# A change to a kernel

A Trainium2 kernel in raw Bass. Each change is traced through the code before it is run; then its result is given, and at the end why.

## The inputs

From the reference program:

~~~python
D_MODEL = 1024
BATCH = 1
SEQ = 1024
DEPTH = 1
N_MLA_HEADS = 4
MLA_NOPE_DIM = 64
MLA_ROPE_DIM = 32
MLA_QK_DIM = MLA_NOPE_DIM + MLA_ROPE_DIM
MLA_V_DIM = 64
MLA_Q_RANK = 384
MLA_KV_RANK = 256
MLA_WIDTH = N_MLA_HEADS * MLA_V_DIM
N_FOX_HEADS = 4
FOX_HEAD_DIM = 64
FOX_WIDTH = N_FOX_HEADS * FOX_HEAD_DIM
FOX_FORGET_BIAS_INIT = 3.0
S5_GROUPS = 16
S5_GROUP_CH = 16
S5_STATE = 64
S5_WIDTH = S5_GROUPS * S5_GROUP_CH
N_BRANCHES = 3
BRANCH_WIDTH = 256
D_FF = 2816
CONV_WIDTH = 3
Q_BLOCK = 128
ROPE_THETA = 10000.0
NORM_EPS = 1e-6
NEG_INF = -1e30
IN_WIDTHS = (MLA_Q_RANK, MLA_KV_RANK, MLA_ROPE_DIM,
             FOX_WIDTH, FOX_WIDTH, FOX_WIDTH, N_FOX_HEADS,
             S5_WIDTH, N_BRANCHES * D_MODEL)
D_IN = sum(IN_WIDTHS)
kernel_name = "hybrid_mla_fox_s5_gated_trunk"
~~~

The reference program's inputs, by name, type and shape:

~~~text
x: float32 [1, 1024, 1024]
positions: int32 [1, 1024]
attn_norm_g: float32 [1, 1024]
w_in: float32 [1, 1024, 4772]
q_lat_norm_g: float32 [1, 384]
w_uq: float32 [1, 384, 4, 96]
kv_lat_norm_g: float32 [1, 256]
w_ukv: float32 [1, 256, 4, 128]
mla_q_norm_g: float32 [1, 96]
mla_k_norm_g: float32 [1, 96]
fox_q_norm_g: float32 [1, 64]
fox_k_norm_g: float32 [1, 64]
fox_f_bias: float32 [1, 4]
s5_lambda_re: float32 [1, 16, 64]
s5_lambda_im: float32 [1, 16, 64]
s5_b_re: float32 [1, 16, 64, 16]
s5_b_im: float32 [1, 16, 64, 16]
s5_c_re: float32 [1, 16, 16, 64]
s5_c_im: float32 [1, 16, 16, 64]
s5_d: float32 [1, 16, 16]
s5_log_step: float32 [1, 16]
s5_w_glu: float32 [1, 256, 256]
s5_b_glu: float32 [1, 256]
w_branch: float32 [1, 3, 256, 1024]
w_out: float32 [1, 1024, 1024]
ffn_norm_g: float32 [1, 1024]
w_up: float32 [1, 1024, 5632]
ffn_conv_w: float32 [1, 3, 5632]
w_down: float32 [1, 2816, 1024]
~~~

## The kernel

This version passes the check below. Parts that the changes do not touch are left out, as marked.

~~~python
from contextlib import ExitStack
import math
import numpy as np
import concourse.bass as bass
from concourse import mybir
F32 = mybir.dt.float32
F32R = mybir.dt.float32r
BF16 = mybir.dt.bfloat16
I32 = mybir.dt.int32
ALU = mybir.AluOpType
ACT = mybir.ActivationFunctionType
AX = mybir.AxisListType
P = 128
T, D, KD = 1024, 1024, 8
TT = T // P
BANK = 512
# ... lines 17 to 24 left out
FF, CONV = 2816, 3
# ... lines 26 to 35 left out
class Chain:
    def __init__(self, sem):
        self.sem, self.n = sem, 0
    def on(self, eng, base=None):
        self.eng, self.base = eng, base
        return self
    def __call__(self, ins):
        ins.then_inc(self.sem, 1)
        self.n += 1
        self.eng.wait_ge(self.sem, self.n if self.base is None else self.base + self.n)
# ... lines 46 to 60 left out
def setup(nc, ctx, ins):
    m = Memory()
    m.nc, m.ctx, m.ins = nc, ctx, ins
# ... lines 64 to 68 left out
    def sem(name):
        m.held.append(m.held_by.enter_context(nc.semaphore(name)))
        return m.held[-1]
    m.held = []
    scope()
    m.scope, m.sem = scope, sem
# ... lines 75 to 81 left out
    def split_in_f(name, off, n):
        return nc.alloc_sbuf_tensor_at(name, [P, n], F32R, offset=f_at + 4 * off)[:]
    m.plain_in_r, m.split_in_f = plain_in_r, split_in_f
# ... lines 85 to 103 left out
    m.scr_act = nc.dram_tensor("scr_act", (FF // P, P, T), F32, kind="Internal").ap()
# ... lines 105 to 108 left out
class NormAndTurn:
    def __init__(self, m, tag, gain, squares_to, scaled_to):
        self.m, self.gain, self.squares_to, self.scaled_to = m, gain, squares_to, scaled_to
        self.rows = cols(m.F, 0, TT, D)
        self.sq_done, self.ms_done, self.rstd_done, self.scaled, self.turned, self.hi_done, self.done = (
            m.sem(f"{tag}_{n}") for n in ("sq", "ms", "rstd", "scaled", "turned", "hi", "lo"))
# ... lines 115 to 156 left out
def stage_load_norm_project(m):
    nc = m.nc
    vec_in, row_in, vec_turned, vec_done, const = (m.sem(n) for n in ("vec_in", "row_in", "vec_turned", "vec_done", "const"))
    nrm = NormAndTurn(m, "attn", m.g_attn, lambda i: cols(m.R, 30720, D), cols(m.F, 0, TT, D))
    x_in = [m.sem(f"x_in{i}") for i in range(TT)]
# ... lines 162 to 173 left out
    raw_in = [m.sem(f"pw_in{i}") for i in range(2)]
    w_hi_done, w_lo_done, prod, out_act, out_dve = (m.sem(n) for n in ("pw_hi", "pw_lo", "p_prod", "p_act", "p_dve"))
    spill = m.spill = m.sem("spill")
    lat_ssq, lat_expo, lat_rstd = m.stat[:, 24:40], m.stat[:, 40:56], m.statb[:, 0:2 * TT]
    lat_parts = ((0, Q_RANK), (Q_RANK, Q_RANK + KV_RANK))
    lat_sq, lat_ms, lat_rstd_done, lat_normed = (m.sem(f"p_lat_{n}") for n in ("sq", "ms", "rstd", "normed"))
    w_src = m.ins["w_in"][0].rearrange("(k p) n -> p k n", p=P)
# ... lines 181 to 190 left out
    def copied(n):
        return sum(len(pieces(i // TT, i % TT)) for i in range(n % 2, n + 1, 2))
    m.gate_fill = GateFill(m, GATE_PLAN)
    with nc.Block() as block:
# ... lines 195 to 223 left out
        def _(pool):
            m.pool_step.on(pool)
            m.pool_step(nc.gpsimd.memset(m.ident[:], 0.0))
            m.pool_step(nc.gpsimd.affine_select(out=m.ident[:], in_=m.ident[:], compare_op=ALU.not_equal, fill=1.0,
                                                base=0, pattern=[[-1, P]], channel_multiplier=1))
            m.pool_step(nc.gpsimd.tensor_copy(m.identb[:], m.ident[:]))
            m.pool_step(nc.gpsimd.memset(m.maskb[:], 0.0))
            nc.gpsimd.affine_select(out=m.maskb[:], in_=m.maskb[:], compare_op=ALU.is_ge, fill=NEG,
                                    base=0, pattern=[[-1, P]], channel_multiplier=1).then_inc(const, 1)
# ... lines 233 to 282 left out
        def _(act):
# ... lines 284 to 319 left out
            for n in range(tiles):
                if n == 4:
                    nrm.hi(act, range(KD + 4, 2 * KD))
                if n % 2 == 0:
                    act.wait_ge(prod, n + 1)
                    for to, first, width in pieces(n // TT, n % TT):
                        nc.scalar.activation(to, m.ps[:, 4 + n % 4, first:first + width], ACT.Copy).then_inc(out_act, 1)
# ... lines 327 to 333 left out
        def _(dve):
# ... lines 335 to 360 left out
            for n in range(tiles):
                if n == 4:
                    nrm.lo(dve, range(KD + 4, 2 * KD))
                if n % 2 == 1:
                    dve.wait_ge(prod, n + 1)
                    for to, first, width in pieces(n // TT, n % TT):
                        nc.vector.tensor_copy(to, m.ps[:, 4 + n % 4, first:first + width]).then_inc(out_dve, 1)
# ... lines 368 to 381 left out
class GateFill:
    PER_HALF = 3 * KD
    def __init__(self, m, plan):
# ... lines 385 to 387 left out
        at = 2 * KD * T
# ... lines 389 to 392 left out
        self.w_in, self.hi, self.lo, self.half_mm, self.out, self.stored = (
            m.lasting_sem(f"gate_{n}") for n in ("w_in", "hi", "lo", "mm", "out", "stored"))
        self.at = {"pe": 0, "act": 0}
        self.copied = self.split = self.loaded = self.saved = 0
        self.w_src = m.ins["w_in"][0].rearrange("(k p) n -> p k n", p=P)
    def load(self, sp):
        u, self.loaded = self.loaded, self.loaded + 1
        if u < self.count:
# ... lines 401 to 403 left out
            sp.dma_start(self.raw, self.w_src[:, :, C_G + n * D + d * P:C_G + n * D + (d + 1) * P]).then_inc(self.w_in, 16)
    def sync(self, sp, units):
        for _ in range(units):
            u, self.saved = self.saved, self.saved + 1
            self.load(sp)
            for half in range(2):
                sp.wait_ge(self.out, 2 * u + half + 1)
                sp.dma_start(self.m.scr_gate[u][:, half * BANK:(half + 1) * BANK], self.stage).then_inc(self.stored, 16)
    def all_stored(self, eng):
        eng.wait_ge(self.stored, 32 * self.count)
    def tensor(self, pe, n):
        m, nc = self.m, self.m.nc
        for i in range(self.at["pe"], self.at["pe"] + n):
            half, j = divmod(i, self.PER_HALF)
            u, h = divmod(half, 2)
            k, which = divmod(j, 3)
# ... lines 420 to 424 left out
            w = (self.w_hi, self.w_hi, self.w_lo)[which][u % 2]
            src = (m.h_hi, m.h_lo, m.h_hi)[which]
            mm = nc.tensor.matmul(m.ps[:, self.banks[half], :], w[:, k, :], src[:, k, h * BANK:(h + 1) * BANK], start=(j == 0), stop=(j == self.PER_HALF - 1))
# ... lines 428 to 441 left out
    def split_hi(self, act, u):
        if u < self.count:
            act.wait_ge(self.w_in, 16 * (u + 1))
# ... lines 445 to 450 left out
    def copy_out(self, act):
        act.wait_ge(self.half_mm, self.copied + 1)
        if self.copied:
            act.wait_ge(self.stored, 16 * self.copied)
# ... lines 455 to 476 left out
assert sum(ATT_FILL) == UNIT
# ... lines 478 to 481 left out
PAIRS = TT // 2
def value_halves(vv, h):
    hi = slice(VD * (h % 2), VD * (h % 2) + VD)
    lo = slice(VD - VD * (h % 2), 2 * VD - VD * (h % 2))
    return vv[h][:, :, hi], vv[h][:, :, lo]
class Attention:
    def __init__(self, m, tag, kd, q_of, k_of, vv, q_t, k_t, p_buf, pt, osum, branch, ready, fill):
        self.m, self.kd, self.q_of, self.k_of, self.vv, self.q_t, self.k_t = m, kd, q_of, k_of, vv, q_t, k_t
        self.p_buf, self.pt, self.osum, self.branch, self.ready, self.fill = p_buf, pt, osum, branch, ready, fill
        (self.scores, self.negmax, self.exped, self.recip, self.normed, self.turned, self.hi, self.lo, self.pv,
         self.o_low, self.o_sum, self.o_hi, self.o_lo) = (m.sem(f"{tag}_{n}") for n in (
             "scores", "negmax", "exp", "recip", "norm", "turned", "hi", "lo", "pv", "o_low", "o_sum", "o_hi", "o_lo"))
        self.nmax, self.rsum, self.rinv = m.stat[:, 0:2], m.stat[:, 2:4], m.stat[:, 4:6]
        self.S = [m.ps[:, 2 * i:2 * i + 2, :].rearrange("p b n -> p (b n)") for i in range(2)]
# ... lines 496 to 501 left out
        self.at = {f: n for n, f in enumerate(fills)}
    def turned_in(self, s):
        h, i = divmod(s, TT)
        which = {3: ("q", h + 1, 0), 5: ("q", h + 1, 1), 6: ("k", h + 1, 0), 7: ("k", h + 1, 1)}
        return [which[i]] if i in which and h + 1 < H else []
    def qk_fills(self, s):
        return [self.at[x] for x in self.turned_in(s)]
    def fills_of(self, what, n):
        return [f for f, x in enumerate(self.fills) if x[:2] == (what, n)]
    def turn(self, pe, f):
# ... lines 512 to 519 left out
        else:
            what, h, half = x
            src = self.q_of if what == "q" else self.k_of
            for j in range(4):
                tr = nc.tensor.transpose(bank[0:self.kd, j * P:(j + 1) * P], src(h, 4 * half + j), m.ident[:])
        tr.then_inc(self.turned, 1)
    def score(self, pe, s):
# ... lines 527 to 532 left out
        S = self.S[s % 2]
        for a in range(0, keys, BANK):
            b = min(keys, a + BANK)
            for n, (x, y) in enumerate(((0, 0), (0, 1), (1, 0))):
                nc.tensor.matmul(S[:, a:b], self.q_t[x][0:kd, i * P:(i + 1) * P], self.k_t[y][0:kd, a:b], start=(n == 0),
                                 stop=(n == 2 and b < keys))
        nc.tensor.matmul(S[:, keys - P:keys], m.identb[:], m.maskb[:], start=False, stop=True).then_inc(self.scores, 1)
# ... lines 540 to 547 left out
        at = (p % 2) * 2 * P
# ... lines 549 to 565 left out
    def tensor(self, pe):
        self.ready(pe)
        for what, n in zip("qk", OPENING):
            for f in self.fills_of(what, 0):
# ... lines 570 to 594 left out
    def place(self, f):
        x = self.fills[f]
        if x[0] == "p":
            _, s, a, n = x
            slot = (s % TT) % 3
            return [self.pt[e][:, a:a + n, slot, :] for e in range(2)], self.m.ps[:, 4 + f % 2, 0:n * P].rearrange("p (j q) -> p j q", q=P)
        what, h, half = x
        to = self.q_t if what == "q" else self.k_t
        return [t[0:self.kd, half * BANK:(half + 1) * BANK] for t in to], self.m.ps[0:self.kd, 4 + f % 2, :]
    def split_hi(self, act, f):
# ... lines 605 to 613 left out
        (hi, _), src = self.place(f)
        self.m.nc.scalar.activation(hi, src, ACT.Copy).then_inc(self.hi, 1)
    def exponent(self, act, s):
# ... lines 617 to 623 left out
        self.m.nc.scalar.activation(self.p_buf[b][:, 0:keys], self.S[b][:, 0:keys], ACT.Exp, bias=self.nmax[:, b:b + 1],
# ... lines 625 to 642 left out
    def scalar(self, act):
        for what in "qk":
            for f in self.fills_of(what, 0):
# ... lines 646 to 668 left out
    def maximum(self, dve, s):
# ... lines 670 to 673 left out
        self.m.nc.vector.tensor_reduce(self.nmax[:, b:b + 1], self.S[b][:, 0:keys], AX.X, ALU.max, negate=True).then_inc(self.negmax, 1)
# ... lines 675 to 681 left out
    def split_lo(self, dve, f):
        (hi, lo), src = self.place(f)
        dve.wait_ge(self.hi, f + 1)
        self.m.nc.vector.tensor_tensor(lo, src, f32(hi), ALU.subtract).then_inc(self.lo, 1)
# ... lines 686 to 696 left out
    def vector(self, dve):
        for what in "qk":
            for f in self.fills_of(what, 0):
# ... lines 700 to 724 left out
def stage_fox(m):
# ... lines 726 to 741 left out
    pt = [cols(m.split_in_f(f"fox_pt{i}", 6272 + i * 3 * T, 3 * T), 0, TT, 3, P) for i in range(2)]
# ... lines 743 to 745 left out
    sq_done, ms_done, rstd_done, const, z_done, e_done, log_done, sum_done, v_hi, prep = (
        m.sem(f"fox_{n}") for n in ("sq", "ms", "rstd", "const", "z", "e", "log", "sum", "v_hi", "prep"))
# ... lines 748 to 754 left out
    with nc.Block() as block:
# ... lines 756 to 759 left out
        def _(pool):
# ... lines 761 to 764 left out
            nc.gpsimd.affine_select(out=upper, in_=ones, compare_op=ALU.is_ge, fill=0.0, base=0,
# ... lines 766 to 782 left out
        def _(pe):
# ... lines 784 to 788 left out
            fill.tensor(pe, (FOX_PREP - 1) * UNIT - sum(OPENING))
# ... lines 790 to 850 left out
def stage_mla(m):
# ... lines 852 to 856 left out
    lat_hi = cols(m.split_in_f("mla_lat_hi", 7168, 5 * T), 0, 5, T)
    lat_lo = [block(i) for i in (0, 4, 5, 6, 1)]
    w_raw = [cols(m.F, 15360, 3, H * QK)] + [cols(m.F, at, 1, H * 2 * NOPE) for at in (16512, 6608)]
    w_lo = [cols(m.split_in_f(f"mla_w_lo{i}", at, r * n), 0, r, n) for i, (at, r, n) in enumerate(((15360, 3, H * QK), (16512, 1, 512), (6608, 1, 512)))]
# ... lines 861 to 871 left out
    k_at = m.split_in_f("mla_kt", 10240, 2 * T)
    k_t = [cols(k_at, i * T, T) for i in range(2)]
    pt = [cols(m.split_in_f(f"mla_pt{i}", i * 3 * T, 3 * T), 0, TT, 3, P) for i in range(2)]
# ... lines 875 to 882 left out
    lat_in, w_in, pos_in, const, pos_t, ms_done, rstd_done, ang_done, rope_done, w_hi_done, w_lo_done, filled, lat_hi_done, lat_lo_done, q_prod, kv_prod, q_out, kv_out, k_out, v_hi, prep = (
        m.sem(f"mla_{n}") for n in ("lat_in", "w_in", "pos_in", "const", "pos_t", "ms", "rstd", "ang", "sincos", "w_hi", "w_lo",
                                    "filled", "lat_hi", "lat_lo", "q_prod", "kv_prod", "q_out", "kv_out", "k_out", "v_hi", "prep"))
    pos_t_done, q_sq, k_sq, sq_read = (m.sem(f"mla_{n}") for n in ("pos_t_done", "q_sq", "k_sq", "sq_read"))
# ... lines 887 to 902 left out
    with nc.Block() as body:
        @body.sync
        def _(sp):
# ... lines 906 to 908 left out
            sp.dma_start(w_raw[0], m.ins["w_uq"][0].rearrange("(k p) h d -> p k (h d)", p=P)).then_inc(w_in, 16)
            for r in range(2):
                sp.dma_start(w_raw[1 + r][:, 0, :], m.ins["w_ukv"][0, r * P:(r + 1) * P].rearrange("p h d -> p (h d)")).then_inc(w_in, 16)
# ... lines 912 to 936 left out
        def _(act):
            fill.scalar(act, MLA_FIRST * UNIT)
            for f in range(10):
                act.wait_ge(filled, f + 1)
                nc.scalar.activation(lat_hi[:, f // 2, lat_cut(f)], m.ps[:, f % 4, :], ACT.Copy, scale=lat_gain(f)).then_inc(lat_hi_done, 1)
                if f == 5:
                    act.wait_ge(w_in, 48)
# ... lines 944 to 971 left out
        def _(pe):
# ... lines 973 to 1003 left out
            fill.tensor(pe, MLA_PREP * UNIT - UNIT // 2 - sum(OPENING))
# ... lines 1005 to 1074 left out
def s5(m, past):
# ... lines 1076 to 1096 left out
    at = [16640]
# ... lines 1098 to 1115 left out
    s = {n: m.sem(f"s5_{n}") for n in names}
# ... lines 1117 to 1143 left out
    def gpsimd(pool):
        nc.gpsimd.iota(ki.bitcast(I32), pattern=[[1, 9]], base=0, channel_multiplier=0).then_inc(s["cst"], 1)
        nc.gpsimd.iota(cidx.bitcast(I32), pattern=[[1, NCH]], base=0, channel_multiplier=0).then_inc(s["cst"], 1)
# ... lines 1147 to 1190 left out
        I = m.ident
# ... lines 1192 to 1259 left out
    def vector(dve):
# ... lines 1261 to 1346 left out
        for f in range(4):
            dve.wait_ge(s["k_ps"], f + 1)
            o = kk[:, 4 * f:4 * f + 4, :]
            src = ps[:, f, :].rearrange("p (g n) -> p g n", g=4)
            step(V.tensor_copy(o[:, :, GC:], src[:, :, GC:]))
            TTo(o[:, :, 0:GC], src[:, :, 0:GC], dmat[:, 4 * f:4 * f + 4, :], ALU.add).then_inc(s["k_cp"], 1)
# ... lines 1353 to 1400 left out
def after(eng, sem, value):
    if isinstance(value, int) and value <= 0:
        return
    eng.wait_ge(sem, value)
class UpProjection:
# ... lines 1406 to 1409 left out
    PAIRS = FF // P
    def __init__(self, m):
# ... lines 1412 to 1418 left out
        self.h = {1: own(m.split_in_f("up_b11", 8192, 4 * T), 0), 2: own(m.split_in_f("up_b21", 12288, 4 * T), 0), 6: own(m.R, 16384), 7: own(m.R, 20480), 4: own(m.R, 24576),
# ... lines 1420 to 1422 left out
        self.up = [cols(m.F, i * T, T) for i in range(2)]
        self.conv = [cols(m.F, (2 + i) * T, T) for i in range(2)]
        self.gated = [cols(m.F, (4 + i) * T, T) for i in range(2)]
        self.w_in = [m.sem(f"up_in{i}") for i in range(2)]
        self.hi = {j: m.sem(f"up_w{j}_hi") for j in range(1, 8)}
        self.lo = {j: m.sem(f"up_w{j}_lo") for j in range(1, 8)}
        self.mm = {j: m.sem(f"up_p{j}") for j in range(1, 8)}
        self.s_done = {j: m.sem(f"up_s{j}") for j in (1, 2, 3, 4)}
        (self.p1_out, self.u2_out, self.p7_out, self.u4_out, self.c11, self.c12, self.c21, self.c22, self.scaled_g, self.scaled_v,
         self.mid, self.conv_g, self.conv_v, self.silu, self.gated_done) = (m.sem(f"up_{n}") for n in (
             "p1_out", "u2_out", "p7_out", "u4_out", "c11", "c12", "c21", "c22", "scaled_g", "scaled_v",
             "conv_mid", "conv_g", "conv_v", "silu", "gated"))
        self.stored = [m.sem(f"up_stored{i}") for i in range(2)]
        self.src = m.ins["w_up"][0].rearrange("(h k p) n -> p h k n", p=P, h=2)
# ... lines 1437 to 1439 left out
    def load(self, sp, i):
        for g in range(2):
            at = g * FF + i * P
            sp.dma_start(self.raw[i % 2][:, g], self.src[:, :, :, at:at + P]).then_inc(self.w_in[i % 2], 16)
    def store(self, sp, i):
        sp.wait_ge(self.gated_done, i + 1)
        sp.dma_start(self.m.scr_act[i], self.gated[i % 2]).then_inc(self.stored[i % 2], 16)
# ... lines 1447 to 1449 left out
    def split_hi(self, act, j, i):
        if j in (1, 2, 4):
            act.wait_ge(self.w_in[i % 2], 32 * (i // 2 + 1))
# ... lines 1453 to 1483 left out
        at = 44 * j + g * self.PAIRS + i
# ... lines 1485 to 1501 left out
    def weight_sums_first(self, dve, i):
        V, raw = self.m.nc.vector, self.raw[i % 2]
        dve.wait_ge(self.w_in[i % 2], 32 * (i // 2 + 1))
# ... lines 1505 to 1513 left out
        dve.wait_ge(self.lo[5], i + 1)
        V.tensor_tensor(self.s[0], raw[:, 0, 1], self.s[1], ALU.subtract).then_inc(self.s_done[4], 1)
        dve.wait_ge(self.s_done[4], i + 1)
        dve.wait_ge(self.lo[6], i + 1)
        V.tensor_tensor(self.s[1], raw[:, 0, 0], raw[:, 1, 0], ALU.subtract).then_inc(self.s_done[3], 1)
    def add_c11(self, dve, i):
        dve.wait_ge(self.mm[2], i + 1)
        dve.wait_ge(self.p1_out, i + 1)
        if i:
            dve.wait_ge(self.conv_g, i)
        self.m.nc.vector.tensor_tensor(self.up[0][:, 0:BANK], self.bank("b", i), self.p1, ALU.add).then_inc(self.c11, 1)
    def add_c21(self, dve, i):
        dve.wait_ge(self.mm[4], i + 1)
        dve.wait_ge(self.u2_out, i + 1)
        self.m.nc.vector.tensor_tensor(self.up[1][:, 0:BANK], self.bank("c", i), self.u2, ALU.add).then_inc(self.c21, 1)
    def add_c22(self, dve, i):
        dve.wait_ge(self.p7_out, i + 1)
        dve.wait_ge(self.u4_out, i + 1)
        if i:
            dve.wait_ge(self.conv_v, i)
        self.m.nc.vector.tensor_tensor(self.up[1][:, BANK:], self.u4, self.p7, ALU.add).then_inc(self.c22, 1)
    def convolve(self, dve, g, i):
        up, c = self.up[g], self.conv[g]
        V = self.m.nc.vector
        dve.wait_ge((self.scaled_g, self.scaled_v)[g], i + 1)
        V.scalar_tensor_tensor(out=c[:, 1:], in0=up[:, 0:T - 1], scalar=self.tap(1, g, i), in1=c[:, 1:], op0=ALU.mult, op1=ALU.add).then_inc(self.mid, 1)
        self.mids += 1
        dve.wait_ge(self.mid, self.mids)
        V.scalar_tensor_tensor(out=c[:, 2:], in0=up[:, 0:T - 2], scalar=self.tap(0, g, i), in1=c[:, 2:], op0=ALU.mult,
                               op1=ALU.add).then_inc((self.conv_g, self.conv_v)[g], 1)
    def gate(self, dve, i):
        dve.wait_ge(self.silu, i + 1)
        dve.wait_ge(self.conv_v, i + 1)
        if i >= 2:
            dve.wait_ge(self.stored[i % 2], 16 * (i // 2))
        self.m.nc.vector.tensor_tensor(self.gated[i % 2], self.conv[0], self.conv[1], ALU.mult).then_inc(self.gated_done, 1)
    def product(self, pe, j, i, parts=range(HK)):
        nc = self.m.nc
        if parts[0] == 0:
            pe.wait_ge(self.lo[j], i + 1)
            if j in (1, 2, 7) and i >= 2:
                pe.wait_ge({1: self.c12, 2: self.c11, 7: self.c21}[j], i - 1)
            if j in (3, 4, 5, 6):
                pe.wait_ge({3: self.u4_out, 4: self.p7_out, 5: self.u2_out, 6: self.p1_out}[j], i + 1)
        o = self.bank(self.SUMS[j], i)
        for k in parts:
            for n, (w, h) in enumerate(((0, 0), (0, 1), (1, 0))):
                mm = nc.tensor.matmul(o, self.w[j][w][:, k, :], self.h[j][k][h], start=(j in self.OPENS and k == 0 and n == 0),
                                      stop=(k == self.HK - 1 and n == 2), skip_group_check=True)
        if parts[-1] == self.HK - 1:
            mm.then_inc(self.mm[j], 1)
class DownProjection:
    ORDER = (2, 1, 7, 6, 4, 5, 3)
    HF = FF // P // 2
    STEPS = 7 * HF
# ... lines 1569 to 1587 stand in the diff
        self.made = {x: n + 1 for n, x in enumerate(order)}
    def sums_at(self, n):
        HF, C = self.HF, self.CHUNKS
        out = []
        for what, first, per, count in (("s3", 19, 2, C), ("t3", 20, 2, C), ("t2", 28, 2, C), ("s2", 29, 2, C), ("t4", 41, 1, HF),
                                        ("s1", 50, 2, C), ("t1", 51, 2, C), ("s4", 63, 1, HF)):
            c, r = divmod(n - first, per)
            if r == 0 and 0 <= c < count:
                out.append((what, c))
        return out
    def step_of(self, j, k):
        return self.ORDER.index(j) * self.HF + k
    def chunk(self, name, c):
# ... lines 1601 to 1630 stand in the diff
        cut = slice(other * BANK, (other + 1) * BANK)
        if name[0] == "a":
            src = self.m.scr_act[f:f + n, :, cut].rearrange("f p t -> p f t")
        else:
            src = self.m.ins["w_down"][0, f * P:(f + n) * P, cut].rearrange("(f p) n -> p f n", p=P)
        sp.dma_start(self.chunk(name, c).rearrange("p (f n) -> p f n", n=BANK), src).then_inc(self.res_in[c], 16)
    def load_first(self, sp, c):
        self.load_chunk(sp, "a11", c)
# ... lines 1639 to 1644 stand in the diff
        sp.wait_ge(self.res_in[c], 16 + 80)
        self.load_chunk(sp, "a22", c)
    QUARTERS = ((0, 0), (1, 0), (1, 1), (0, 1))
    def load_x(self, sp, n):
        if n:
            sp.wait_ge(self.added, (2, 6, 8)[n - 1])
        r, c = self.QUARTERS[n]
        sp.dma_start(self.x, self.m.scr_x[r * BANK:(r + 1) * BANK, c * BANK:(c + 1) * BANK].rearrange("(t p) n -> p t n", p=P)).then_inc(self.x_in, 16)
    def write_out(self, sp, n):
        sp.wait_ge(self.added, (4, 10, 12)[n])
        r, c = self.QUARTERS[n]
        to = self.m.ins["out"][0, r * BANK:(r + 1) * BANK, c * BANK:(c + 1) * BANK].rearrange("(t p) n -> p t n", p=P)
        sp.dma_start(to, (self.c1, self.c2, self.c1)[n]).then_inc(self.saved, 16)
    def write_last(self, sp, t):
        sp.wait_ge(self.added, 15 + t)
        sp.dma_start(self.m.ins["out"][0, t * P:(t + 1) * P, BANK:2 * BANK], self.x[:, t, :]).then_inc(self.saved, 16)
    def split_hi(self, act, n):
        j, k = self.ORDER[n // self.HF], n % self.HF
        c = k // 2
# ... lines 1664 to 1670 stand in the diff
            sums = {7: (("s3", c), ("t3", c)), 6: (("s2", c), ("t2", c)), 4: (("t4", k),), 5: (("s1", c), ("t1", c)), 3: (("s4", k),)}[j]
            act.wait_ge(self.summed, max(self.made[x] for x in sums))
        self.m.nc.scalar.activation(self.hi_of[n % 3], self.pair(n)[0], ACT.Copy).then_inc(self.hi, 1)
    def copy_second(self, act, j):
        act.wait_ge(self.mm, self.step_of(j, self.HF - 1) + 1)
        if j == 2:
            act.wait_ge(self.up.stored[0], 16 * self.HF)
        else:
            act.wait_ge(self.saved, 16)
        for i in range(2):
            self.m.nc.scalar.activation(self.c1[:, 2 * i:2 * i + 2, :], self.banks(j, i), ACT.Copy).then_inc(self.copied, 1)
    def banks(self, j, i):
        b = self.BANKS[j][2 * i]
        return self.m.ps[:, b:b + 2, :]
    def split_lo(self, dve, n):
        dve.wait_ge(self.hi, n + 1)
        self.m.nc.vector.tensor_tensor(self.lo_of[n % 3], self.pair(n)[0], f32(self.hi_of[n % 3]), ALU.subtract).then_inc(self.lo, 1)
    def sum(self, dve, what, c):
        V, Q = self.m.nc.vector, self.chunk
        last = min(2 * c + 1, self.HF - 1)
        if what == "s3":
            dve.wait_ge(self.res_in[c], 16 + 80)
            dve.wait_ge(self.lo, self.step_of(1, last) + 1)
            ins = V.tensor_tensor(Q("a11", c), Q("a11", c), Q("a21", c), ALU.subtract)
        elif what == "t3":
            dve.wait_ge(self.res_in[c], 16 + 80)
            ins = V.tensor_tensor(Q("b12", c), Q("b22", c), Q("b12", c), ALU.subtract)
        elif what == "t2":
            dve.wait_ge(self.summed, self.made["t3", c])
            dve.wait_ge(self.lo, self.step_of(1, last) + 1)
            ins = V.tensor_tensor(Q("b11", c), Q("b12", c), Q("b11", c), ALU.add)
        elif what == "s2":
            dve.wait_ge(self.res_in[c], 16 + 96)
            dve.wait_ge(self.lo, self.step_of(7, last) + 1)
            ins = V.tensor_tensor(Q("a11", c), Q("a22", c), Q("a11", c), ALU.subtract)
        elif what == "s1":
            dve.wait_ge(self.summed, self.made["s3", c])
            ins = V.tensor_tensor(Q("a21", c), Q("a21", c), Q("a22", c), ALU.add)
        elif what == "t1":
            dve.wait_ge(self.summed, self.made["t4", last])
# ... lines 1711 to 1721 stand in the diff
    def add_x_to_copy(self, dve, j):
        n = {2: 0, 7: 2}[j]
        dve.wait_ge(self.copied, 2 + n)
        dve.wait_ge(self.x_in, 16 + 16 * (n + 1))
        for i in range(2):
            c = self.c1[:, 2 * i:2 * i + 2, :]
            self.m.nc.vector.tensor_tensor(c, c, self.x[:, 2 * i:2 * i + 2, :], ALU.add).then_inc(self.added, 1)
    def add_p1(self, dve):
        dve.wait_ge(self.mm, self.step_of(1, self.HF - 1) + 1)
        for i in range(2):
            dve.wait_ge(self.added, 1 + i)
            c = self.c1[:, 2 * i:2 * i + 2, :]
            self.m.nc.vector.tensor_tensor(c, self.banks(1, i), c, ALU.add).then_inc(self.added, 1)
    def add_x_to_p6(self, dve):
        dve.wait_ge(self.mm, self.step_of(6, self.HF - 1) + 1)
        dve.wait_ge(self.x_in, 16 + 32)
        dve.wait_ge(self.up.stored[1], 16 * self.HF)
        for i in range(2):
            self.m.nc.vector.tensor_tensor(self.c2[:, 2 * i:2 * i + 2, :], self.banks(6, i), self.x[:, 2 * i:2 * i + 2, :], ALU.add).then_inc(self.added, 1)
    def add_p4(self, dve):
        dve.wait_ge(self.mm, self.step_of(4, self.HF - 1) + 1)
        for i in range(2):
            dve.wait_ge(self.added, 5 + i)
            c = self.c2[:, 2 * i:2 * i + 2, :]
            self.m.nc.vector.tensor_tensor(c, self.banks(4, i), c, ALU.add).then_inc(self.added, 1)
    def add_p5(self, dve):
        dve.wait_ge(self.mm, self.step_of(5, self.HF - 1) + 1)
        for i in range(2):
            dve.wait_ge(self.added, 7 + i)
            c = self.c1[:, 2 * i:2 * i + 2, :]
            self.m.nc.vector.tensor_tensor(c, self.banks(5, i), c, ALU.add).then_inc(self.added, 1)
        dve.wait_ge(self.x_in, 16 + 64)
        for i in range(2):
            x = self.x[:, 2 * i:2 * i + 2, :]
            self.m.nc.vector.tensor_tensor(x, self.banks(5, i), x, ALU.add).then_inc(self.added, 1)
    def add_p3(self, dve, t):
        dve.wait_ge(self.last, t + 1)
        dve.wait_ge(self.added, 13 + t // 2)
        self.m.nc.vector.tensor_tensor(self.x[:, t, :], self.m.ps[:, self.BANKS[3][t], :], self.x[:, t, :], ALU.add).then_inc(self.added, 1)
    def step(self, pe, n):
        nc, HF, FT = self.m.nc, self.HF, 2 * self.HF
        j, k = self.ORDER[n // HF], n % HF
        if k == 0:
            if j == 2:
                pe.wait_ge(self.up.c12, FT - 1)
                pe.wait_ge(self.up.c11, FT - 1)
            elif j == 1:
                pe.wait_ge(self.up.c11, FT)
                pe.wait_ge(self.up.c21, FT)
                pe.wait_ge(self.up.c12, FT)
            elif j in (7, 4):
                pe.wait_ge(self.copied, {7: 2, 4: 4}[j])
            else:
                pe.wait_ge(self.added, {6: 4, 5: 6, 3: 10}[j])
        pe.wait_ge(self.lo, n + 1)
        i = self.pair(n)[1]
        (a_hi, b_hi), (a_lo, b_lo) = ((h[n % 3][:, i, :], h[n % 3][:, 1 - i, :]) for h in (self.hi_of, self.lo_of))
        for t in range(4):
# ... lines 1780 to 1783 left out
            mm = nc.tensor.matmul(o, a_lo[:, cut], b_hi, start=False, stop=(k == HF - 1), skip_group_check=True)
# ... lines 1785 to 1788 left out
def stage_s5_combine_out_ffn(m):
# ... lines 1790 to 1802 left out
    slot = (0, 1, 0, 1, 2, 3, 4, 0)
# ... lines 1804 to 1809 left out
    w_in = [m.sem(f"branch_w_in{i}") for i in range(2)]
    gate_in = [m.sem(f"gate_in{i}") for i in range(UNITS)]
    wo_in = [m.sem(f"out_w_in{i}") for i in range(5)]
    hi_done, lo_done, proj_mm, sig_done, mul_done, add_done, sum_done, mg_hi, mg_lo = (
        m.sem(f"gates_{n}") for n in ("w_hi", "w_lo", "proj", "sigmoid", "mul", "add", "sum", "merged_hi", "merged_lo"))
    wo_hi_done, wo_lo_done = (m.sem(f"out_{n}") for n in ("w_hi", "w_lo"))
# ... lines 1816 to 1825 left out
    def load_raw(sp, it, u):
        d, n = tile_of(it, u)
        after(sp, lo_done, it * UNITS + u - 1)
        sp.dma_start(raw[u % 2], branch_src[n][:, :, bass.ds(d * P, P)]).then_inc(w_in[u % 2], 16)
    def load_out(sp, k):
        if freed_by[k]:
            sp.wait_ge(wo_lo_done, freed_by[k])
        sp.dma_start(wo_raw[slot[k]], m.ins["w_out"][0, k * P:(k + 1) * P, :]).then_inc(wo_in[slot[k]], 16)
    def split(act, it, u):
        if u >= UNITS:
            it, u = it + 1, u - UNITS
        after(act, w_in[u % 2], (it * (UNITS // 2) + u // 2 + 1) * 16)
# ... lines 1838 to 1847 left out
    def project(pe, it, u):
        n = u % NB
        hi, lo = w_hi[u % 2], w_lo[u % 2]
        after(pe, lo_done, it * UNITS + u + 1)
        after(pe, mul_done, it * UNITS + u - 1)
        for k in range(2):
            for w, src in ((hi, m.br_hi), (hi, m.br_lo), (lo, m.br_hi)):
                for half in range(2):
                    cut = slice(half * BANK, (half + 1) * BANK)
                    mm = nc.tensor.matmul(proj_ps[u % 2][:, cut], w[:, k, :], src[:, 2 * n + k, cut], start=(k == 0 and w is hi and src is m.br_hi),
# ... lines 1858 to 1895 left out
        @block.tensor
        def _(pe):
            branch.tensor(pe)
            for u in range(READY):
                project(pe, 0, u)
        @block.vector
        def _(dve):
            branch.vector(dve)
            for u in range(READY):
                gate_product(dve, 0, u)
    past_scope.close()
    out_mm, x_add, x_in = (m.sem(f"out_{n}") for n in ("mm", "add", "x_in"))
    up = UpProjection(m)
    row_trips = [m.sem(f"row_trips{t}") for t in range(TT)]
    down = DownProjection(m, up, row_trips)
    HK = UpProjection.HK
    LAST = up.PAIRS - 1
    ssq, rstd, expo = m.stat[:, 0:TT], m.stat[:, 8:8 + TT], m.stat[:, 16:16 + TT]
    junk = m.F[:, 16384:16896].bitcast(BF16)
    b12 = cols(m.F, 16384, BANK)
    t1, t3, t2, t4 = (cols(m.F, 16896 + i * BANK, BANK) for i in range(4))
    sq_done, ms_done, rstd_done, scaled, turned_a, hi_a, lo_a, turned_b, b12_out, b22_hi, b22_lo = (
        m.sem(f"ffnn_{n}") for n in ("sq", "ms", "rstd", "scaled", "turned_a", "hi_a", "lo_a", "turned_b", "b12", "b22_hi", "b22_lo"))
    t_done, t_hi, t_lo = (m.sem(f"ffnn_t{n}") for n in ("", "_hi", "_lo"))
    made = {j: n + 1 for n, j in enumerate((1, 3, 2, 4))}
    split_as = {j: n + 1 for n, j in enumerate((2, 3, 1, 4))}
    T_OF = {1: (t1, 5), 2: (t2, 6), 3: (t3, 7), 4: (t4, 4)}
    with nc.Block() as block:
        @block.sync
        def _(sp):
            for u in range(READY + 2, UNITS):
                load_gate(sp, 0, u)
                load_raw(sp, 0, u)
            with sp.Fori(1, ITERS) as it:
                for u in range(UNITS):
                    load_gate(sp, it, u)
                    load_raw(sp, it, u)
            load_out(sp, 2), load_out(sp, 3)
            sp.wait_ge(sum_done, KD)
            for k in range(4, KD):
                load_out(sp, k)
            sp.wait_ge(mul_done, ALL)
            sp.dma_start(rows, m.ins["x"][0].rearrange("(i p) d -> p i d", p=P)).then_inc(x_in, 16)
            sp.wait_ge(wo_lo_done, 4)
            up.load(sp, 0)
            for t in range(TT):
                sp.wait_ge(x_add, 2 * t + 2)
                sp.dma_start(m.scr_x[t * P:(t + 1) * P, :], rows[:, t, :]).then_inc(row_trips[t], 16)
            sp.wait_ge(out_mm, 2 * TT)
            up.load(sp, 1)
            sp.wait_ge(t_lo, 4 * HK)
            up.load(sp, 2)
            for i in range(1, LAST + 1):
                if i + 2 <= LAST:
                    sp.wait_ge(up.lo[4], i + 1)
# ... lines 1951 to 1994 stand in the diff
        @block.scalar
        def _(act):
            A = nc.scalar.activation
            def merged_hi(d, u):
                after(act, sum_done, d + 1)
                A(m.R[:, bass.ds(d * T, T)], total[u // NB % 2], ACT.Copy).then_inc(mg_hi, 1)
            def out_split(k):
                act.wait_ge(wo_in[slot[k]], 16 * (1 + sum(slot[j] == slot[k] for j in range(k))))
                A(wo_hi[k], wo_raw[slot[k]], ACT.Copy).then_inc(wo_hi_done, 1)
            def body(it, first=False, last=False):
                for u in range(READY if first else 0, UNITS):
                    if not (last and u == UNITS - 1):
                        split(act, it, u + 1)
                    d, n = tile_of(it, u)
                    sigmoid(act, it, u)
                    if n == 0:
                        merged_hi(d - 1, u + NB)
                    if first and u >= 4:
                        out_split(u - 4)
            body(0, first=True)
            with act.Fori(1, ITERS - 1) as it:
                body(it)
            body(ITERS - 1, last=True)
            act.wait_ge(proj_mm, ALL)
            out_split(2)
            merged_hi(KD - 1, NB)
            for k in range(3, KD):
                out_split(k)
            def square(t):
                act.wait_ge(x_add, 2 * t + 2)
                if t == 0:
                    act.wait_ge(wo_lo_done, KD)
                A(junk, rows[:, t, :], ACT.Square, accum_out=ssq[:, t:t + 1]).then_inc(sq_done, 1)
                act.wait_ge(sq_done, t + 1)
            def first_half_hi(k):
                act.wait_ge(turned_a, k + 1)
                A(up.h[1 + k // HK][k % HK][0], ps[:, 4 + k % 4, :], ACT.Copy, scale=m.g_ffn[:, k:k + 1]).then_inc(hi_a, 1)
            for t in range(4):
                square(t)
            act.wait_ge(out_mm, TT)
            for j in (1, 2, 5, 6, 4):
                up.split_hi(act, j, 0)
            square(4)
            for k in range(HK):
                first_half_hi(k)
            square(5)
            for k in range(HK, KD):
                first_half_hi(k)
            for j in (3, 7):
                up.split_hi(act, j, 0)
            square(6)
            square(7)
            up.copy_p1(act, 0)
            for i in range(HK):
                act.wait_ge(turned_b, i + 1)
                if i:
                    act.wait_ge(t_done, 4 * (i - 1) + made[3])
                A(b12, ps[:, 5, :], ACT.Copy, scale=m.g_ffn[:, i:i + 1]).then_inc(b12_out, 1)
# ... lines 2053 to 2055 left out
                for j in (2, 3, 1, 4):
                    src, prod = T_OF[j]
                    act.wait_ge(t_done, 4 * i + made[j])
                    A(up.h[prod][i][0], src, ACT.Copy).then_inc(t_hi, 1)
# ... lines 2060 to 2067 left out
            for i in range(1, LAST + 1):
                more = i < LAST
# ... lines 2070 to 2091 left out
            up.scale_v(act, LAST)
            down.split_hi(act, 2)
            up.copy_c12(act, LAST)
            up.scale_g(act, LAST)
            down.split_hi(act, 3)
            up.gate_silu(act, LAST)
# ... lines 2098 to 2102 left out
        def _(dve):
# ... lines 2104 to 2113 left out
            def out_split(k):
                dve.wait_ge(wo_hi_done, k + 1)
                V.tensor_tensor(wo_lo[k], wo_raw[slot[k]], f32(wo_hi[k]), ALU.subtract).then_inc(wo_lo_done, 1)
# ... lines 2117 to 2144 left out
            def scale(t):
                dve.wait_ge(rstd_done, t + 1)
                dve.wait_ge(row_trips[t], 16)
# ... lines 2148 to 2184 left out
            for i in range(HK):
# ... lines 2186 to 2189 left out
                S = V.scalar_tensor_tensor
                S(out=t1, in0=ps[:, 4, :], scalar=g1, in1=b12, op0=ALU.mult, op1=ALU.subtract).then_inc(t_done, 1)
                dve.wait_ge(b22_hi, i + 1)
                S(out=t3, in0=ps[:, 7, :], scalar=g2, in1=b12, op0=ALU.mult, op1=ALU.subtract).then_inc(t_done, 1)
                dve.wait_ge(t_done, 4 * i + made[3])
                S(out=t2, in0=ps[:, 4, :], scalar=g1, in1=t3, op0=ALU.mult, op1=ALU.add).then_inc(t_done, 1)
                hi, lo = up.h[3][i]
                S(out=lo, in0=ps[:, 7, :], scalar=g2, in1=f32(hi), op0=ALU.mult, op1=ALU.subtract).then_inc(b22_lo, 1)
                dve.wait_ge(t_done, 4 * i + made[2])
                S(out=t4, in0=ps[:, 6, :], scalar=g2, in1=t2, op0=ALU.mult, op1=ALU.subtract).then_inc(t_done, 1)
                if i == 0:
                    up.split_lo(dve, 1, 1)
                for j in (2, 3, 1, 4):
                    src, prod = T_OF[j]
                    hi, lo = up.h[prod][i]
                    dve.wait_ge(t_hi, 4 * i + split_as[j])
                    V.tensor_tensor(lo, src, f32(hi), ALU.subtract).then_inc(t_lo, 1)
# ... lines 2207 to 2211 left out
            for i in range(1, LAST + 1):
                more = i < LAST
# ... lines 2214 to 2233 left out
            up.add_c22(dve, LAST)
            up.add_c21(dve, LAST)
            down.split_lo(dve, 1)
            up.convolve(dve, 1, LAST)
            down.split_lo(dve, 2)
            up.convolve(dve, 0, LAST)
            down.split_lo(dve, 3)
            up.gate(dve, LAST)
            for n in range(4, down.STEPS):
                for what, c in down.sums_at(n):
                    down.sum(dve, what, c)
# ... lines 2245 to 2273 left out
        def _(pe):
# ... lines 2275 to 2341 left out
            for i in range(2, LAST + 1):
                for j, n in ((1, i), (4, i - 1), (3, i - 1), (2, i), (6, i), (7, i), (5, i)):
                    up.product(pe, j, n)
            up.product(pe, 4, LAST)
            up.product(pe, 3, LAST)
# ... lines 2347 to 2355 left out
_INS = ["x", "positions", "attn_norm_g", "w_in", "q_lat_norm_g", "w_uq", "kv_lat_norm_g", "w_ukv", "mla_q_norm_g", "mla_k_norm_g",
        "fox_q_norm_g", "fox_k_norm_g", "fox_f_bias", "s5_lambda_re", "s5_lambda_im", "s5_b_re", "s5_b_im", "s5_c_re", "s5_c_im",
        "s5_d", "s5_log_step", "s5_w_glu", "s5_b_glu", "w_branch", "w_out", "ffn_norm_g", "w_up", "ffn_conv_w", "w_down"]
# ... lines 2359 to 2371 left out
~~~

## The check

Each version is built for the chip and then run in the instruction-level simulator with its race detector on. The run must end, and the outputs must be finite and agree with the reference within bounds. A version can fail by a data race, a semaphore race, a deadlock, NaN or inf, wrong values, a read of memory that it has not written, or a refusal by the build. The simulator fills memory that was never written with NaN and refuses most reads of bytes that still belong to an earlier tile. The race detector takes semaphore waits and drains, with what follows from them, as order. Queue order serves between TensorE's matmuls and transposes, except in the row-tile case below; on another engine it does not order a compute instruction's write after an earlier compute instruction's read, whatever the distance. It also counts as data races, when nothing orders them, two engines on one PSUM bank and 32-partition quadrant, reads included; two matmuls from different row tiles of one tiling mode into one bank and quadrant; and two Pool instructions in which different Q7 cores both read or both write the same 16 partitions, the cores being counted from each operand's start partition. A wait on an engine's compute instruction covers its earlier compute instructions. Most reads of SBUF or PSUM bytes last written under another tensor's name are refused, padding included.

## Change 1, to the kernel above

~~~diff
--- before.py
+++ after.py
@@ -1569,19 +1569,21 @@
     CHUNKS = (HF + 1) // 2
     BANKS = {j: (2, 3, 4, 5) if j in (1, 6, 5) else (6, 7, 0, 1) for j in range(1, 8)}
     OPENS = (2, 1, 7, 3)
-    SLOTS = 4
+    SLOTS = 8
+    EARLY = 4
     F0 = RW
     def __init__(self, m, up, row_trips):
         self.m, self.up = m, up
         self.all = m.plain_in_r("down_all", 0, RW + 18432)
-        ops = [m.split_in_f(f"down_ops{i}", 10240 + i * 4 * BANK, 4 * BANK) for i in range(3)]
+        ops = [m.split_in_f(f"down_ops{i}", 12288 + i * 4 * BANK, 4 * BANK) for i in range(3)]
         self.hi_of, self.lo_of = ([a[:, e * 2 * BANK:(e + 1) * 2 * BANK].rearrange("p (i n) -> p i n", i=2) for a in ops] for e in range(2))
         H = self.HF * BANK
         self.at = {"a21": 0, "b12": H, "b22": 2 * H, "a11": 3 * H, "b11": 4 * H, "a22": 5 * H}
-        self.a_slot, self.b_slot = self.F0 + 8192, self.F0 + 16384
+        self.slots = self.F0 + 8192
         self.x, self.c1, self.c2 = (cols(self.all, self.F0 + 1024 + i * 4 * BANK, 4, BANK) for i in range(3))
         self.x_in, self.res_in = row_trips[0], row_trips[2:2 + self.CHUNKS]
         self.slot_in = [m.sem(f"down_slot_in{i}") for i in range(self.SLOTS)]
+        self.wide_in = [(row_trips[1], 16), (up.w_in[0], 16 * FF // P), (up.w_in[1], 16 * FF // P), (m.sem("down_wide_in"), 0)]
         self.hi, self.lo, self.mm, self.summed, self.copied, self.added, self.last, self.saved = (
             m.sem(f"down_{n}") for n in ("hi", "lo", "mm", "summed", "copied", "added", "last", "saved"))
         order = [x for n in range(self.STEPS) for x in self.sums_at(n)]
@@ -1601,30 +1603,43 @@
         return self.all[:, self.at[name] + 2 * c * BANK:self.at[name] + min(2 * c + 2, self.HF) * BANK]
     def pair(self, n):
         j, k = self.ORDER[n // self.HF], n % self.HF
-        s = self.use(n) % self.SLOTS * BANK if j in (2, 4, 3) else 0
-        a = self.a_slot + s if j in (2, 3) else self.at[{1: "a11", 7: "a11", 6: "a11", 4: "a22", 5: "a21"}[j]] + k * BANK
-        b = self.b_slot + s if j in (2, 4) else self.at[{1: "b11", 7: "b12", 6: "b11", 5: "b11", 3: "b22"}[j]] + k * BANK
+        at = {x: y + k * BANK for x, y in self.at.items()}
+        if j == 2:
+            early = k < self.EARLY
+            a = self.slot(2, k) if early else self.at["a21"] + (k - self.EARLY) * BANK
+            b = self.slot(2, k + self.EARLY) if early else self.at["b12"] + (k - self.EARLY) * BANK
+        else:
+            a, b = {1: (at["a11"], at["b11"]), 7: (at["a11"], at["b12"]), 6: (at["a11"], at["b11"]), 5: (at["a21"], at["b11"]),
+                    4: (at["a22"], self.slot(4, k)), 3: (self.slot(3, k), at["b22"])}[j]
         base = self.all[:, min(a, b):min(a, b) + BANK]
         return bass.AP(base.tensor, base.offset, [list(base.ap[0]), [abs(a - b), 2], [1, BANK]]), 0 if a < b else 1
-    def use(self, n):
-        j, k = self.ORDER[n // self.HF], n % self.HF
-        return {2: 0, 4: 1, 3: 2}[j] * self.HF + k
-    def step_of_use(self, u):
-        return self.step_of((2, 4, 3)[u // self.HF], u % self.HF)
-    def slot_full(self, u):
-        return sum(32 if v < self.HF else 16 for v in range(u % self.SLOTS, u + 1, self.SLOTS))
-    def load_slot(self, sp, u):
-        HF, S = self.HF, self.SLOTS
-        k, which = u % HF, u // HF
-        if u >= S:
-            sp.wait_ge(self.lo, self.step_of_use(u - S) + 1)
-        f, s = HF + k, u % S * BANK
-        if which in (0, 2):
-            sp.wait_ge(self.up.stored[f % 2], 16 * (f // 2 + 1))
-            sp.dma_start(self.all[:, self.a_slot + s:self.a_slot + s + BANK], self.m.scr_act[f][:, 0:BANK]).then_inc(self.slot_in[u % S], 16)
-        if which in (0, 1):
-            sp.dma_start(self.all[:, self.b_slot + s:self.b_slot + s + BANK],
-                         self.m.ins["w_down"][0, f * P:(f + 1) * P, 0:BANK]).then_inc(self.slot_in[u % S], 16)
+    def slot_number(self, j, k):
+        return {2: k, 4: k + 5, 3: k}[j] % self.SLOTS
+    def slot(self, j, k):
+        return self.slots + self.slot_number(j, k) * BANK
+    def slot_full(self, j, k):
+        users = [(2, x) for x in range(8)] + [(4, x) for x in range(self.HF)] + [(3, x) for x in range(self.HF)]
+        mine = [x for x in users if self.slot_number(*x) == self.slot_number(j, k)]
+        return 16 * (mine.index((j, k)) + 1)
+    def load_slot(self, sp, j, k):
+        if j == 4:
+            sp.wait_ge(self.lo, self.EARLY if k < self.SLOTS else self.step_of(4, k - self.SLOTS) + 1)
+        if j == 3:
+            sp.wait_ge(self.lo, self.step_of(4, k + 3) + 1 if k < self.SLOTS else self.step_of(3, k - self.SLOTS) + 1)
+        to = self.all[:, self.slot(j, k):self.slot(j, k) + BANK]
+        features = j == 3 or (j == 2 and k < self.EARLY)
+        f = self.HF + (k % self.EARLY if j == 2 else k)
+        src = self.m.scr_act[f][:, 0:BANK] if features else self.m.ins["w_down"][0, f * P:(f + 1) * P, 0:BANK]
+        sp.dma_start(to, src).then_inc(self.slot_in[self.slot_number(j, k)], 16)
+    def load_wide(self, sp, c):
+        k = self.EARLY + 2 * c
+        n = min(2, self.HF - k)
+        if k + n == self.HF:
+            sp.wait_ge(self.up.stored[1], 16 * self.HF)
+        f = self.HF + k
+        to = [self.chunk(name, c)[:, 0:n * BANK].rearrange("p (f n) -> p f n", n=BANK) for name in ("a21", "b12")]
+        sp.dma_start(to[0], self.m.scr_act[f:f + n, :, 0:BANK].rearrange("f p t -> p f t")).then_inc(self.wide_in[c][0], 16)
+        sp.dma_start(to[1], self.m.ins["w_down"][0, f * P:(f + n) * P, 0:BANK].rearrange("(f p) n -> p f n", p=P)).then_inc(self.wide_in[c][0], 16)
     def load_chunk(self, sp, name, c):
         half, other = int(name[1 if name[0] == "b" else 2]) - 1, int(name[2 if name[0] == "b" else 1]) - 1
         f, n = half * self.HF + 2 * c, min(2, self.HF - 2 * c)
@@ -1639,6 +1654,8 @@
         self.load_chunk(sp, "b11", c)
     def load_second(self, sp, c):
         sp.wait_ge(self.res_in[c], 16 + 32)
+        if c < len(self.wide_in):
+            sp.wait_ge(self.lo, min(self.EARLY + 2 * c + 2, self.HF))
         for name in ("a21", "b12", "b22"):
             self.load_chunk(sp, name, c)
     def load_third(self, sp, c):
@@ -1664,7 +1681,12 @@
         if n >= 3:
             act.wait_ge(self.mm, n - 2)
         if j == 2:
-            act.wait_ge(self.slot_in[self.use(n) % self.SLOTS], self.slot_full(self.use(n)))
+            if k < self.EARLY:
+                act.wait_ge(self.slot_in[k], 16)
+                act.wait_ge(self.slot_in[k + self.EARLY], 16)
+            else:
+                sem, base = self.wide_in[(k - self.EARLY) // 2]
+                act.wait_ge(sem, base + 32)
         elif j == 1:
             act.wait_ge(self.res_in[c], 16 + 32)
         else:
@@ -1711,11 +1733,10 @@
             dve.wait_ge(self.lo, self.step_of(6, last) + 1)
             ins = V.tensor_tensor(Q("b11", c), Q("b22", c), Q("b11", c), ALU.subtract)
         else:
-            j, at, name = {"t4": (4, self.b_slot, "b11"), "s4": (3, self.a_slot, "a11")}[what]
-            u = self.use(self.step_of(j, c))
-            dve.wait_ge(self.slot_in[u % self.SLOTS], self.slot_full(u))
+            j, name = {"t4": (4, "b11"), "s4": (3, "a11")}[what]
+            dve.wait_ge(self.slot_in[self.slot_number(j, c)], self.slot_full(j, c))
             dve.wait_ge(self.summed, self.made["t2" if what == "t4" else "s2", c // 2])
-            slot = self.all[:, at + u % self.SLOTS * BANK:at + u % self.SLOTS * BANK + BANK]
+            slot = self.all[:, self.slot(j, c):self.slot(j, c) + BANK]
             other = self.at[name] + c * BANK
             ins = V.tensor_tensor(slot, slot, self.all[:, other:other + BANK], ALU.subtract)
         ins.then_inc(self.summed, 1)
@@ -1951,44 +1972,42 @@
                     up.load(sp, i + 2)
                 if i == LAST:
                     sp.wait_ge(up.mm[2], LAST + 1)
-                    for u in range(down.SLOTS):
-                        down.load_slot(sp, u)
+                    for k in range(down.EARLY):
+                        down.load_slot(sp, 2, k)
+                        down.load_slot(sp, 2, k + down.EARLY)
                 up.store(sp, i - 1)
             sp.wait_ge(up.mm[7], LAST + 1)
             down.load_first(sp, 0), down.load_first(sp, 1)
-            sp.wait_ge(up.mm[4], LAST + 1)
+            sp.wait_ge(up.mm[3], LAST + 1)
+            for c in range(3):
+                down.load_wide(sp, c)
             down.load_first(sp, 2)
+            up.store(sp, LAST)
+            down.load_wide(sp, 3)
             for c in range(3, 6):
-                down.load_slot(sp, c + 1)
                 down.load_first(sp, c)
-            up.store(sp, LAST)
             down.load_x(sp, 0)
-            sp.wait_ge(up.mm[3], LAST + 1)
-            for c in range(4):
-                down.load_slot(sp, c + 7)
+            for c in range(6):
                 down.load_second(sp, c)
-            down.load_second(sp, 4), down.load_second(sp, 5)
             sp.wait_ge(up.c21, LAST + 1)
             sp.wait_ge(up.c22, LAST + 1)
             for c in range(6):
                 down.load_third(sp, c)
-            for u in range(11, 15):
-                down.load_slot(sp, u)
+            for k in range(down.SLOTS):
+                down.load_slot(sp, 4, k)
             down.load_x(sp, 1)
             down.write_out(sp, 0)
-            for u in range(15, 18):
-                down.load_slot(sp, u)
+            for k in range(down.SLOTS, down.HF):
+                down.load_slot(sp, 4, k)
             down.load_x(sp, 2)
-            for u in range(18, 24):
-                down.load_slot(sp, u)
+            for k in range(6):
+                down.load_slot(sp, 3, k)
             down.load_x(sp, 3)
-            down.load_slot(sp, 24), down.load_slot(sp, 25)
+            down.load_slot(sp, 3, 6), down.load_slot(sp, 3, 7)
             down.write_out(sp, 1)
-            for u in range(26, 29):
-                down.load_slot(sp, u)
+            for k in range(down.SLOTS, down.HF):
+                down.load_slot(sp, 3, k)
             down.write_out(sp, 2)
-            for u in range(29, 33):
-                down.load_slot(sp, u)
             for t in range(4):
                 down.write_last(sp, t)
             sp.wait_ge(down.saved, 7 * 16)
~~~

### Trace

1. Hunks in order.
   - Constants: SLOTS 4→8, `EARLY = 4`. The `ops` operands move from F 10240 to F 12288. `self.slots = self.F0 + 8192` replaces `a_slot` and `b_slot`. New `wide_in` semaphores are `row_trips[1]`, `up.w_in[0]`, `up.w_in[1]` and `down_wide_in`, with bases.
   - `pair`, `slot_number`, `slot`, `slot_full` and `load_slot` are rewritten. `load_wide` is new and fills the a21 and b12 chunks.
   - `load_second` gains a wait on `lo`.
   - `split_hi` for j == 2 waits on slot or wide semaphores.
   - `sum` for t4/s4 uses the new slots.
   - Sync queue: new order of loads. `load_wide(0..2)` comes before `up.store(sp, LAST)`, and `load_wide(3)` after it.

2. Sizes. FF // P = 22, so HF = 11, LAST = 21, CHUNKS = 6 and STEPS = 77. Slots take F 8192..12288 (8 × 512). `ops` take 12288 + 3 × 2048 = 18432, exactly the end of `down_all`. The two ranges are disjoint, and each is accessed under its own name: slots under `down_all`, operands under `down_ops`.

3. Are those bytes free? F 8192..12288 is `up_b11` and 12288..16384 is `up_b21`, read by products 1 and 2. The slot loads follow `sp.wait_ge(up.mm[2], LAST + 1)`. In the PE loop, (1, 21) is issued before (2, 21), and the Trainium skill's tensor engine page says matmuls complete in program order. Both are therefore finished. ScalarE writes operand 0 only after `slot_in[0]` and `slot_in[4]`, which inherit that wait. F 16384..18432 was the old `b_slot`, filled by DMA after the same wait. Closed.

4. Slot schedule. For j = 2, k = 0..3 uses slots k and k+4, each +16. Then j = 4 uses (k+5) % 8: k = 0 gives 5, k = 3 gives 0, k = 8 gives 5 again. For k < 8 it waits `lo >= 4`, which covers all early readers, since `split_lo` itself waits on `hi`. For k = 8 it waits for `step_of(4, 0) + 1`, the slot's previous user. For j = 3, k = 0 uses slot 0, last held by (4, 3); the wait is `step_of(4, k + 3) + 1`. k = 7 pairs with (4, 10), and k = 8 with (3, 0). `slot_full` for slot 5: (2,5), (4,0), (4,8), (3,5) give 16, 32, 48, 64. The counts agree.

5. Reused semaphores. `w_in[0]` receives two DMAs of 16 for each even pair: 11 × 32 = 352 = `16 * FF // P`; odd is equal. `row_trips[1]` stands at 16 from its row store. `split_hi` waits base + 32, the full count of the two wide DMAs, so a partial fill of one cannot pass for the other. No fault there.

6. `load_second` overwrites a21/b12 chunk c. For c = 0 the wait is `lo >= 6`, covering n = 4 and 5, the readers of wide chunk 0; c = 2 gives 10; c = 3 gives min(12, 11) = 11. Its other wait, `res_in[c] >= 48`, is the row trip plus a11 and b11. Covered.

7. Are the a21/b12 bytes free for `load_wide(0..2)`, now before the `gated_done` wait in `up.store(sp, LAST)`? The wait `up.mm[3] >= LAST + 1` covers all products and what fed them. Where `p1`, `u2`, `p7` and `u4` lie is left out, so a clash with them cannot be shown either way.

8. DRAM side of the early loads. The old `load_slot` had `sp.wait_ge(self.up.stored[f % 2], 16 * (f // 2 + 1))` before any read of `scr_act[f]`. The new `load_slot` has none. Does anything order j = 2's reads of f = 11..14 after their stores? At i = 21, before `up.store(sp, 20)`, SP last waited `gated_done >= 20` in `store(19)`. `gate(19)` had waited `stored[1] >= 144`, meaning stores 1..17 odd, and `gate(18)` `stored[0] >= 144`, stores 0..16 even. Rows 11..14 are inside. Closed by the wait in `gate`.

9. The same question for `load_wide`, where f = 11 + 4 + 2c. Before it SP has passed `store(20)`'s `gated_done >= 21`. That brings `gate(20)`, which waited `stored[0] >= 160` (stores 0..18 even), and `gate(19)` with odd stores to 17.
   - c = 0: f = 15, 16. Covered.
   - c = 1: f = 17, 18. Covered, just.
   - c = 2: k = 8, n = 2, f = 19, 20. The only wait in the method is under `if k + n == self.HF`; 10 is not 11, so nothing is waited for.

10. Could another path order store 20 before that read? Its completion is `stored[0]` = 176. The printed waiter for 176 is `copy_second` at j = 2, `act.wait_ge(self.up.stored[0], 16 * self.HF)`, which follows all of product 2 of the down projection, including steps that need this very wide chunk. A `gate(22)` does not exist. The waits SP takes after issuing store 20 are `up.mm[7]` and `up.mm[3]` at 22. Product 3 waits on `lo[3]` and `u4_out`; neither printed chain touches `stored`.

11. Store 19 as well: only `gate(21)` waits `stored[1] >= 160`. SP learns of it through `up.store(sp, LAST)`, which is issued after `load_wide(2)`. So row 19's store has no printed order before the read either.

12. Does the common SP queue help? The Trainium skill's DMA page says that two DMAs through one engine or queue are not ordered in writes, and that a DMA reading what an earlier DMA wrote must wait on the completion semaphore. Store 20 writes `scr_act[20]`, all 1024 columns; `load_wide(2)` reads columns 0..512 of it. The bytes overlap and nothing orders them.

13. c = 3: f = 21, preceded by `store(21)` and by `stored[1] >= 176`, the total of 11 stores. Sound. That wait arrives after the c = 2 read was issued, and it does not cover `stored[0]`.

14. The remaining order. `load_x(0)` still follows `gated_done >= 22`, and `load_third` follows it too. The j = 3 loads k = 0..5 before `load_x(3)` need `lo` only to step (4, 8); k = 6, 7 follow it. No cycle is found.

15. Weighing. The one fault is the lost `stored` wait: `load_wide(2)` reads `scr_act[19:21]` while stores 19 and 20 have no completion wait before it, with row 20 the firmest case. The missing edge does not depend on timing, so the race detector should report it, even where the data would arrive in time. The forecast is a data race in DRAM.

Verdict before the run: it fails with a data race (chance of passing: 6 in 100).

### Result

The version failed with a data race.

~~~text
RaceCondition: Single-core race (core 0)
READ(scr_act) without proper synchronization with prior op WRITE(scr_act) that updates up_stored1 to 160, but this READ only waited on up_stored1 >= 144 since its last clear or decrement (1 increments before that are not counted). Both are SDMA packets (numbered per (queue, engine) ring, over the whole run, in the order their producers registered them): prior is packets on HWDGE queue of SP (qSPDynamicHW) engines 0,1,2,3,4,5,6,7,8,9,10,11,12,13,14,15 (#285 on engine 0); current is packets on HWDGE queue of SP (qSPDynamicHW) engines 0,1,2,3,4,5,6,7,8,9,10,11,12,13,14,15 (#303 on engine 0): same [cut]
Prior Instruction I-7567 :  SP DMACopy wait:S[up_gated]>=20 out=[dt.float32@scr_act_set+2490368:[[1024, 128], [1, 1024]]] in=[dt.float32@plain_arena_set+5120:[[18944, 128], [1, 1024]]] queue=qSPDynamicHW mode=Copy oob_is_err=True cce_op=AluOpType.bypass single_packet=False ant_dge_precooked=True  update:S[up_stored1]+=16
Current Instruction I-7589 :  SP DMACopy out=[dt.float32@down_all_7318_set+2048:[[51200, 128], [512, 2], [1, 512]]] in=[dt.float32@scr_act_set+2490368:[[1024, 128], [131072, 2], [1, 512]]] queue=qSPDynamicHW mode=Copy oob_is_err=True cce_op=AluOpType.bypass single_packet=False ant_dge_precooked=True  update:S[up_in1]+=16
~~~

## Trying a fix

Step 11 found the reported pair: offset 2490368 is row 19, `up_stored1` to 160 is its store, 144 covers only row 17, and `up_in1` marks `load_wide(2)`. Steps 9 and 10 add row 20. Every row read needs its own completion count in `load_wide`.

~~~diff
--- before.py
+++ after.py
@@ -1635,7 +1635,7 @@
         k = self.EARLY + 2 * c
         n = min(2, self.HF - k)
-        if k + n == self.HF:
-            sp.wait_ge(self.up.stored[1], 16 * self.HF)
         f = self.HF + k
+        for r in range(f, f + n):
+            sp.wait_ge(self.up.stored[r % 2], 16 * (r // 2 + 1))
         to = [self.chunk(name, c)[:, 0:n * BANK].rearrange("p (f n) -> p f n", n=BANK) for name in ("a21", "b12")]
         sp.dma_start(to[0], self.m.scr_act[f:f + n, :, 0:BANK].rearrange("f p t -> p f t")).then_inc(self.wide_in[c][0], 16)
~~~

For c = 2 the loop waits `stored[1] >= 160` and `stored[0] >= 176`; c = 3 keeps 176. Those stores are already issued, so no cycle arises. Lower counts for c = 0 and 1 are safe, since `gate` orders later stores after the counted ones. The left-out places of `p1` and `u2` could still hide a clash with the early chunks, though likely they lie elsewhere. Chance of passing: 80 in 100.

The patched version passed the check.

The run confirms the repair; the patched version was not run on a chip. It cures the fault: `load_wide(2)` now starts after stores 19 and 20 have completed. The waits for c = 0 and 1 repeat what `gate` already ensured. The overlap of stores 19 and 20 with that load was the fault itself. `store(21)`, queued behind the new waits, now also follows the completion of store 20; it already followed that of store 19, since `gate(21)` waits for `stored[1] >= 160`. The forecast's worry about `p1` and `u2` rested on left-out lines; the check found no clash there.

## Why change 1 failed

The deciding rule is from the Trainium skill's DMA page: a DMA that reads what an earlier DMA wrote must wait on its completion semaphore, since one queue does not order them. Before the change, `load_slot` waited on `stored[f % 2]` for each feature row it read. The new guard in `load_wide` served the last chunk alone. A chip could therefore read stale features.

The trace in hindsight. The forecast of a data race was right. Steps 9 and 11 decided it, and both hold. The message shows row 19, the case of step 11; the row 20 race, which step 15 calls the "firmest case", is not in it, though the patched version waits for that row as well. Step 15 omits that `load_third(4)` reads rows 19 and 20 of `scr_act` too; the waits in `load_wide(2)`, earlier on SP, cover that read as well. Step 7 rested on left-out lines; the patched version keeps the same placement, and the check finds no clash there.

To carry over. When DMA loads of a DRAM scratch are merged or moved ahead of later waits on the same queue, check for every row read, not just the last, which completion wait covers its store before the load is issued.
